# A change to a kernel

A Trainium2 kernel in Tile. Each change is traced through the code before it is run; then its result is given, and at the end why.

## The inputs

From the reference program:

~~~python
D_MODEL = 1024
BATCH = 1
SEQ = 512
DEPTH = 1
GRID_W = 64
CTX_LEN = 256
HEAD_DIM = 64
ROPE_BASE = 10000.0
EPS = 1e-6
BLK = 128
A_HEADS = 8
A_KV_HEADS = 2
WINDOW = 128
SSM_HEADS = 16
SSM_HEADDIM = 64
SSM_INNER = SSM_HEADS * SSM_HEADDIM
SSM_GROUPS = 2
SSM_STATE = 128
SSM_CONV = 3
SSM_CHUNK = 128
SSM_BC = SSM_GROUPS * SSM_STATE
SSM_XBC = SSM_INNER + 2 * SSM_BC
C_HEADS = 8
C_KV_HEADS = 2
D_FF = 2816
FFN_CONV = 3
A_Q_W = A_HEADS * HEAD_DIM
A_KV_W = A_KV_HEADS * HEAD_DIM
C_Q_W = C_HEADS * HEAD_DIM
C_KV_W = C_KV_HEADS * HEAD_DIM
IN_WIDTH = (A_Q_W + 2 * A_KV_W) + (SSM_INNER + SSM_XBC + 2 * SSM_HEADS) + (C_Q_W + 2 * C_KV_W) + 3 * D_MODEL
kernel_name = 'hybrid_swa_ssd_gridattn_convffn_prefix'
_drawn_inputs = setup_inputs
def setup_inputs(seed: int = 0) -> dict:
    key = jax.random.key(seed)
    ks = jax.random.split(key, 32)
    f32 = jnp.float32
    def nrm(k, shape, scale):
        return jax.random.normal(k, shape, f32) * scale
    d = D_MODEL
    dt0 = jnp.exp(jax.random.uniform(ks[11], (DEPTH, 2, SSM_HEADS), f32, math.log(1e-3), math.log(1e-1)))
    return {
        'x': nrm(ks[0], (BATCH, SEQ, d), 1.0),
        'c': nrm(ks[1], (BATCH, d), 1.0),
        'ctx': nrm(ks[2], (BATCH, CTX_LEN, d), 1.0),
        'c_ctx': nrm(ks[3], (d,), 1.0),
        'w_mod': nrm(ks[4], (DEPTH, d, 6 * d), 0.5 * d ** -0.5),
        'b_mod': nrm(ks[5], (DEPTH, 6 * d), 0.02),
        'norm1': 1.0 + nrm(ks[6], (DEPTH, d), 0.05),
        'norm2': 1.0 + nrm(ks[7], (DEPTH, d), 0.05),
        'w_in': nrm(ks[8], (DEPTH, d, IN_WIDTH), d ** -0.5),
        'a_sink': nrm(ks[9], (DEPTH, A_HEADS), 0.5),
        'ssm_conv_w': nrm(ks[10], (DEPTH, SSM_CONV, SSM_XBC), SSM_CONV ** -0.5),
        'ssm_conv_b': nrm(ks[12], (DEPTH, SSM_XBC), 0.02),
        'ssm_A_log': jnp.log(jax.random.uniform(ks[13], (DEPTH, 2, SSM_HEADS), f32, 1.0, 16.0)),
        'ssm_dt_bias': dt0 + jnp.log(-jnp.expm1(-dt0)),
        'ssm_D': 1.0 + nrm(ks[14], (DEPTH, SSM_HEADS), 0.1),
        'ssm_norm': 1.0 + nrm(ks[15], (DEPTH, SSM_INNER), 0.05),
        'c_q_norm': 1.0 + nrm(ks[16], (DEPTH, HEAD_DIM), 0.05),
        'c_k_norm': 1.0 + nrm(ks[17], (DEPTH, HEAD_DIM), 0.05),
        'w_oa': nrm(ks[18], (DEPTH, A_Q_W, d), A_Q_W ** -0.5),
        'w_ob': nrm(ks[19], (DEPTH, SSM_INNER, d), SSM_INNER ** -0.5),
        'w_oc': nrm(ks[20], (DEPTH, C_Q_W, d), C_Q_W ** -0.5),
        'w_out': nrm(ks[21], (DEPTH, d, d), d ** -0.5),
        'ffn_w_up': nrm(ks[22], (DEPTH, d, D_FF), d ** -0.5),
        'ffn_w_gate': nrm(ks[23], (DEPTH, d, D_FF), d ** -0.5),
        'ffn_conv_w': nrm(ks[24], (DEPTH, FFN_CONV, D_FF), FFN_CONV ** -0.5),
        'ffn_conv_b': nrm(ks[25], (DEPTH, D_FF), 0.02),
        'ffn_w_down': nrm(ks[26], (DEPTH, D_FF, d), D_FF ** -0.5),
        'final_norm': 1.0 + nrm(ks[27], (d,), 0.05),
    }
def setup_inputs(seed=0):
    import zlib
    import numpy as np
    out = dict(_drawn_inputs(seed))
    spreads = {}
    factors = {'ctx': 3.911,
     'norm1': 4.273,
     'norm2': 3.5,
     'a_sink': 8.0,
     'ssm_conv_b': 8.0,
     'ssm_D': 200.0,
     'ssm_norm': 6.69,
     'c_q_norm': 8.0,
     'c_k_norm': 8.0,
     'ffn_conv_b': 8.0}
    for name, (base, spread) in spreads.items():
        noise = np.random.default_rng([zlib.crc32(name.encode()), seed]).standard_normal(out[name].shape)
        drawn = base * np.exp(spread * noise) if base else spread * noise
        out[name] = jnp.asarray(drawn.astype(out[name].dtype))
    for name, factor in factors.items():
        out[name] = (out[name] * factor).astype(out[name].dtype)
    return out
~~~

## The kernel

This version passes the check below. Parts that the changes do not touch are left out, as marked.

~~~python
import heapq
from bisect import insort as _insort
import numpy as np
import concourse.bass as bass
import concourse.tile as tile
from concourse import mybir
F32 = mybir.dt.float32
F32R = mybir.dt.float32r
AF = mybir.ActivationFunctionType
ALU = mybir.AluOpType
AX = mybir.AxisListType
PSUM = bass.MemoryType.PSUM
DRAM = bass.MemoryType.DRAM
EPS = 1e-6
NEG = -1.0e30
_COLS = {}
_n = 0
for _name, _w in (("cc", 16), ("norm1", 8), ("norm2", 8), ("ssmn", 8), ("bm1", 16), ("bm2", 16),
                  ("xw", 36), ("xb", 12), ("fw", 66), ("fb", 22), ("sel", 2), ("mhalf", 12)):
    _COLS[_name] = (_n, _n + _w)
    _n += _w
NCOLS = _n
_ROWS = {}
# ... lines 24 to 27 left out
NROWS = _n
_MATS = ["ident", "U", "Lo", "SL", "SU", "ones", "mL", "mR"]
KINDS = list(range(12))
def insort(lst, item):
    _insort(lst, item, key=lambda x: x[0])
class _View:
    def __init__(self, t, ops, sh, lo, hi, dtype):
        self.t, self.ops, self.sh, self.lo, self.hi, self.dtype = t, ops, sh, lo, hi, dtype
    @property
    def shape(self):
        return [self.hi - self.lo] + list(self.sh.shape)
    def _then(self, op, sh, lo=None, hi=None, dtype=None):
        return _View(self.t, self.ops + [op], sh, self.lo if lo is None else lo, self.hi if hi is None else hi, dtype or self.dtype)
    def __getitem__(self, key):
        key = key if isinstance(key, tuple) else (key,)
        if self.t.dram:
            return self._then(("get", key), self.sh)
        lo, hi, _ = key[0].indices(self.hi - self.lo)
        return self._then(("get", key), self.sh[key[1:]], self.lo + lo, self.lo + hi)
    def bitcast(self, dt):
        return self._then(("call", "bitcast", (dt,), {}), self.sh, dtype=dt)
    def unsqueeze(self, d):
        return self._then(("call", "unsqueeze", (d,), {}), np.expand_dims(self.sh, d - 1))
    def broadcast_to(self, shape):
        return self._then(("call", "broadcast_to", (shape,), {}), np.broadcast_to(self.sh, shape[1:]))
    def rearrange(self, pat, **kw):
        def side(x):
            out, grp = [], None
            for w in x.replace("(", " ( ").replace(")", " ) ").split():
                if w == "(":
                    grp = []
                elif w == ")":
                    out.append(grp)
                    grp = None
                elif grp is None:
                    out.append([w])
                else:
                    grp.append(w)
            return out[1:]
        if self.t.dram:
            return self._then(("call", "rearrange", (pat,), kw), self.sh)
        l, r = (side(x) for x in pat.split("->"))
        size = dict(kw)
        for n, grp in zip(self.sh.shape, l):
            known = int(np.prod([size[w] for w in grp if w in size]))
            for w in grp:
                if w not in size:
                    size[w] = n // known
        flat = [w for grp in l for w in grp]
        sh = self.sh.reshape([size[w] for w in flat]).transpose([flat.index(w) for grp in r for w in grp])
        sh = sh.reshape([int(np.prod([size[w] for w in grp])) for grp in r])
        return self._then(("call", "rearrange", (pat,), kw), sh)
    def real(self):
        v = self.t.got
        for op in self.ops:
            v = v[op[1]] if op[0] == "get" else getattr(v, op[1])(*op[2], **op[3])
        return v
    def span(self):
        return self.lo, self.hi, int(self.sh.min()), int(self.sh.max())
class _Tile:
    def __init__(self, pool, shape, dt, tag, bufs, name):
        self.pool, self.shape, self.dt, self.tag, self.bufs, self.name = pool, shape, dt, tag, bufs, name
        self.got, self.ops, self.left = None, [], 0
        self.log = []
        self.dram = pool.kw.get("space") == DRAM
    def make(self):
        self.got = self.pool.got.tile(self.shape, self.dt, tag=self.tag, name=self.name, bufs=self.bufs)
class _Pool:
    def __init__(self, kw, cost):
        self.kw, self.got, self.cm, self.tiles = kw, None, None, []
        self.open = self.close = None
class _Op:
    __slots__ = ("eng", "fn", "dur", "key", "deps", "users", "need", "tiles", "first", "ready", "start", "end", "lat", "got", "what")
class Plan:
    def __init__(self, tc):
        self.tc, self.nc = tc, tc.nc
        self.ops, self.prio, self.side, self.lane, self.n = [], 0, 0, "", 0
        self.queue, self.hold = {}, set()
        self.pools, self.lastpool = [], None
        nc = tc.nc
        self.act, self.dve, self.gps, self.pe, self.sp = (_Eng(self, e, n) for e, n in (
            (nc.scalar, "act"), (nc.vector, "dve"), (nc.gpsimd, "pool"), (nc.tensor, "pe"), (nc.sync, "dma")))
    def op(self, eng, fn, dur, reads, writes, lat=0.0, rmw=False):
        o = _Op()
        o.eng, o.fn, o.dur, o.key, o.lat = eng, fn, dur, (self.prio if eng == "pe" else self.side, len(self.ops)), lat
        o.deps, o.users, o.tiles, o.ready, o.start, o.end = set(self.hold), [], set(), 0.0, None, None
        for views, wr in ((reads, False), (writes, True)):
            for v in views:
                t = v.t
                o.tiles.add(t)
                dram = t.dram
                a, b, c, d = v.span()
                if t.pool.kw.get("space") == PSUM:
                    a, b, c, d = 0, 128, c // 512 * 512, d // 512 * 512 + 511
                keep = []
                for (q, w, s) in t.log:
                    hit = s[0] < b and a < s[1] and s[2] <= d and c <= s[3]
                    if dram:
                        hit = w and not wr
                    if hit and (wr or w):
                        o.deps.add(q)
                    if not (hit and wr and not dram and a <= s[0] and s[1] <= b and c <= s[2] and s[3] <= d):
                        keep.append((q, w, s))
                keep.append((o, wr, (a, b, c, d)))
                t.log = keep
        o.deps.discard(o)
        for t in o.tiles:
            o.deps.add(t.pool.open)
            if not t.ops:
                t.q.append(t)
            t.ops.append(o)
        self.ops.append(o)
        return o
    def pool(self, **kw):
        p = _Pool(kw, None)
        def enter():
            p.cm = self.tc.tile_pool(**kw)
            p.got = p.cm.__enter__()
        p.open = self.op("none", enter, 0.0, [], [])
        if self.lastpool:
            p.open.deps.add(self.lastpool)
        self.lastpool = p.open
        return p
    def shut(self, p):
        o = self.op("none", lambda: p.cm.__exit__(None, None, None), 0.0, [], [])
        for t in p.tiles:
            o.deps.update(t.ops)
        o.deps.add(self.lastpool)
        self.lastpool = o
    def tile(self, p, shape, dt, tag, bufs, lane=None):
        self.n += 1
        lane = self.lane if lane is None else lane
        t = _Tile(p, list(shape), dt, tag, p.kw["bufs"] if bufs is None else bufs, f"{tag}_{self.n}")
        p.tiles.append(t)
        t.q = self.queue.setdefault((id(p), tag, lane), [])
        t.lane = (id(p), tag, lane)
        t.cap = CAPS.get((tag, lane), 99)
        t.grp = (id(p), tag) if (tag, lane) in HOLD else None
        return _View(t, [], np.arange(int(np.prod(shape[1:]))).reshape(shape[1:]) if not t.dram else np.zeros(1, int), 0, shape[0], dt)
    def run(self):
        for o in self.ops:
            o.need = len(o.deps)
            for d in o.deps:
                d.users.append(o)
        for o in self.ops:
            for t in o.tiles:
                t.left += 1
        ready = {e: [] for e in ("act", "dve", "pool", "pe", "dma", "none")}
        free = {e: 0.0 for e in ready}
        used = {}
        order, ev, now, seq = [], [], 0.0, 0
        for o in self.ops:
            if o.need == 0:
                insort(ready[o.eng], (o.key, o))
        while True:
            moved = True
            while moved:
                moved = False
                for e in ready:
                    if not ready[e] or free[e] > now + 1e-9:
                        continue
                    blocked = set()
                    for i, (_, o) in enumerate(ready[e]):
                        fresh = [t for t in o.tiles if t.left > 0 and t.got is None]
                        tags = {}
                        for t in fresh:
                            tags.setdefault((id(t.pool), t.tag), []).append(t)
                        ok = True
                        for g, ts_ in tags.items():
                            if g in blocked or used.get(g, 0) + len(ts_) > ts_[0].bufs:
                                ok = False
                                blocked.add(g)
                            elif any(t not in t.q[:len(ts_)] or used.get(t.lane, 0) >= t.cap or (t.grp and used.get((t.grp, "H"), 0) >= 3) for t in ts_):
                                ok = False
                        if not ok:
                            continue
                        for g, ts_ in tags.items():
                            used[g] = used.get(g, 0) + len(ts_)
                            for t in ts_:
                                t.got = True
                                t.q.remove(t)
                                used[t.lane] = used.get(t.lane, 0) + 1
                                if t.grp:
                                    used[t.grp, "H"] = used.get((t.grp, "H"), 0) + 1
                        del ready[e][i]
                        o.start = now
                        free[e] = now + o.dur
                        o.end = now + o.dur + o.lat
                        seq += 1
                        heapq.heappush(ev, (o.end, seq, 0, o))
                        if o.lat:
                            heapq.heappush(ev, (free[e], seq, 2, None))
                        order.append(o)
                        moved = True
                        break
            if not ev:
                break
            now = ev[0][0]
            while ev and ev[0][0] <= now + 1e-9:
                _, _, kind, o = heapq.heappop(ev)
                if kind == 0:
                    for t in o.tiles:
                        t.left -= 1
                        if t.left == 0:
                            used[(id(t.pool), t.tag)] -= 1
                            used[t.lane] -= 1
                            if t.grp:
                                used[t.grp, "H"] -= 1
                    for u in o.users:
                        u.need -= 1
                        hop = HOP.get((o.eng, u.eng), 0.0)
                        u.ready = max(u.ready, now + hop)
                        if u.need == 0:
                            if u.ready <= now + 1e-9:
                                insort(ready[u.eng], (u.key, u))
                            else:
                                seq += 1
                                heapq.heappush(ev, (u.ready, seq, 1, u))
                elif kind == 1:
                    insort(ready[o.eng], (o.key, o))
        if len(order) != len(self.ops):
            held = {}
            for o in self.ops:
                for t in o.tiles:
                    if t.got and t.left:
                        held.setdefault(t.tag, set()).add((t.lane[2], t.name, t.left, tuple(x.key for x in t.ops if x.end is None)[:3]))
            stuck = [(e, o.key, [(t.tag, t.lane[2]) for t in o.tiles if not t.got]) for e, r in ready.items() for _, o in r[:6]]
            raise RuntimeError(f"the plan stops at {len(order)} of {len(self.ops)} at {now}:\n" + "\n".join(map(str, stuck)) + "\n" + "\n".join(
                f"{k}: {v}" for k, v in held.items() if k in {x[0] for q in stuck for x in q[2]}))
        for o in self.ops:
            for t in o.tiles:
                t.got = None
        for o in order:
            for t in sorted(o.tiles, key=lambda t: t.name):
                if t.got is None:
                    t.make()
            o.got = o.fn()
        self.length = now
HOP = {("dve", "dve"): 0.127, ("act", "act"): 0.13, ("pool", "pool"): 0.1, ("pe", "act"): 0.2, ("pe", "dve"): 0.2, ("act", "pe"): 0.27, ("dve", "pe"): 0.26, ("act", "dve"): 0.142, ("dve", "act"): 0.128,
       ("dve", "pool"): 0.155, ("pool", "dve"): 0.07, ("pool", "act"): 0.08, ("dma", "act"): 0.0, ("dma", "dve"): 0.0, ("dma", "pool"): 0.0,
       ("dma", "pe"): 0.0, ("act", "dma"): 1.24, ("dve", "dma"): 1.22}
CAPS = {("b", k): v for k, v in (("pv", 1), ("tp", 2), ("pg", 2), ("pt", 1), ("fg", 2), ("ft", 1), ("chain", 3), ("mod", 1), ("merge", 3), ("yb", 1), ("dt", 1))}
CAPS["raw", "mod"] = 1
HOLD = {("b", k) for k in ("pv", "pg", "fg", "dt", "mod")}
_RATE = {"act": (0.833, 55.0), "dve": (1.042, 69.0), "pool": (1.9, 70.0)}
class _Eng:
    def __init__(self, plan, real, name):
        self._p, self._r, self._n = plan, real, name
    def __getattr__(self, m):
        def call(*args, **kw):
            vs = [a for a in args if isinstance(a, _View)]
            out = args[0] if args else kw["out"]
            writes = [out] if isinstance(out, _View) else []
            reads = [a for a in args[1:] if isinstance(a, _View)]
            for k, v in kw.items():
                if isinstance(v, _View):
                    (writes if k == "accum_out" else reads).append(v)
            n = max(int(np.prod(a.shape[1:])) for a in vs)
            lat = 0.0
            if self._n == "pe":
                n = int(np.prod(out.shape[1:]))
                if m == "transpose" or args[1].dtype == F32:
                    dur = 107.0 if m == "transpose" else max(400.0, n * 1.667)
                else:
                    dur = max(100.0, n * 0.4205)
                if not kw.get("start", True):
                    reads.append(out)
            elif self._n == "dma":
                side = out if isinstance(out, _View) else args[1]
                other = args[1] if side is out else out
                n = int(np.prod(side.shape if not (isinstance(side, _View) and side.t.dram) else other.shape))
                dur, lat = n * 4 / 360.0, 2200.0
            else:
                rate, fix = _RATE[self._n]
                if self._n == "dve" and m in ("tensor_scalar", "tensor_copy") and not any(a.t.pool.kw.get("space") == PSUM for a in vs):
                    rate = 0.53
                if self._n == "act":
                    fix += 93.0 * sum(isinstance(v, _View) for v in kw.values())
                if self._n == "dve" and m in ("tensor_scalar", "scalar_tensor_tensor"):
                    fix += 62.0 * sum(isinstance(v, _View) for v in args[2:4 if m == "tensor_scalar" else 3])
                if self._n == "pool" and kw.get("op") == ALU.pow:
                    rate, fix = 165.0, 300.0
                if m == "reciprocal":
                    rate = 8.3
                if self._n == "pool" and m == "tensor_scalar":
                    rate = 3.7
                dur = fix + rate * n
            f = getattr(self._r, m)
            res = lambda a: a.real() if isinstance(a, _View) else a
            def fn():
                return f(*[res(a) for a in args], **{k: res(v) for k, v in kw.items()})
            o = self._p.op(self._n, fn, dur / 1e3, reads, writes, lat / 1e3)
            o.what = (m, n)
            return o
        return call
def emit(tc, A, dbg=None):
    P = Plan(tc)
    act, dve, pool, pe, sync = P.act, P.dve, P.gps, P.pe, P.sp
    def T(pl, shape, dt=F32, tag=None, bufs=None, lane=None):
        return P.tile(pl, shape, dt, tag, bufs, lane)
    def DBG(name, ap):
        if dbg is not None and name in dbg:
            sync.dma_start(dbg[name], ap if ap.dtype == F32 else ap.bitcast(F32))
    def split(hi, lo, src, he=None, le=None):
        if he is None or he is act:
            act.activation(hi, src, AF.Copy)
        else:
            he.tensor_copy(hi, src)
        (le or dve).tensor_tensor(lo, src, hi.bitcast(F32), op=ALU.subtract)
    opened = {}
    def openp(name, **kw):
        opened[name] = P.pool(name=name, **kw)
        return opened[name]
    def closep(name):
        P.shut(opened.pop(name))
    def ph(n, lane="", side=None):
        P.prio, P.lane, P.side = n, lane, n if side is None else side
    cst = openp("cst", bufs=1, side="left")
    wp = openp("wp", bufs=3, side="left")
    fil = openp("fil", bufs=5, side="left")
    hp = openp("hp", bufs=1, side="left")
    yp = openp("yp", bufs=1, side="right")
    hcp = openp("hcp", bufs=1, side="right")
    psb = openp("psb", bufs=4, space=PSUM)
    psS = openp("psS", bufs=2, space=PSUM)
    dr = openp("dr", bufs=1, space=DRAM)
    def bank(shape=(128, 512), lane=None):
        return T(psb, list(shape), F32, "b", lane=lane)
    def S2(shape=(128, 1024)):
        return T(psS, list(shape), F32, "S")
    def ftile(shape=(128, 512), dt=F32):
        return T(fil, list(shape), dt, "f")
    def wchunk(src, le=None):
        raw = T(wp, [128, 1024], F32, "raw", bufs=3)
        sync.dma_start(raw, src)
        hi = T(wp, [128, 1024], F32R, "whi")
        lo = T(wp, [128, 1024], F32R, "wlo")
        split(hi, lo, raw, le=le)
        return hi, lo
    cols = T(cst, [128, NCOLS], F32, "cols")
    sync.dma_start(cols, A["cols"])
    mats = T(cst, [128, len(_MATS), 128], F32, "mats")
    sync.dma_start(mats, A["mats"])
    rows = T(cst, [128, NROWS], F32, "rows")
    cs = T(cst, [128, 2, 4, 64], F32, "cs")
    def col(name, i=None, j=None):
        a, b = _COLS[name]
        if i is None:
            return cols[:, a:b]
        return cols[:, a + i:a + (i + 1 if j is None else j)]
    def row(name):
        a, b = _ROWS[name]
        return rows[:, a:b]
    M = {n: mats[:, i, :] for i, n in enumerate(_MATS)}
    ident = M["ident"]
    def rstd(out, ss, n, scale):
        dve.tensor_scalar(out, ss, scale, EPS, op0=ALU.mult, op1=ALU.add)
        pool.tensor_tensor(out, out, col("mhalf", 0, n), op=ALU.pow)
    p0 = openp("p0", bufs=1, side="left")
    sch = T(p0, [128, 16], F32, "sch")
    dve.tensor_scalar(sch, col("cc"), 0.5, None, op0=ALU.mult)
    sct = T(p0, [128, 16], F32, "sct")
    act.activation(sct, sch, AF.Tanh)
    sc = T(cst, [128, 16], F32, "sc")
    dve.scalar_tensor_tensor(sc, sct, 1.0, sch, op0=ALU.add, op1=ALU.mult)
    cp = T(p0, [128, 8, 4], F32R, "cp")
    scv = sc.rearrange("p (v k) -> p k v", v=2)
    act.activation(cp[:, :, 0:4:2], scv, AF.Copy)
    dve.tensor_tensor(cp[:, :, 1:4:2], scv, cp[:, :, 0:4:2].bitcast(F32), op=ALU.subtract)
    xs = []
    ss = T(p0, [128, 6], F32, "ss")
    rs = T(p0, [128, 6], F32, "rs")
    for b in range(6):
        xt = T(p0, [128, 1024], F32, "x", bufs=6)
        sync.dma_start(xt, A["x"][b * 128:(b + 1) * 128] if b < 4 else A["ctx"][(b - 4) * 128:(b - 3) * 128])
        xs.append(xt)
    sync.dma_start(rows, A["rows"])
    sync.dma_start(cs, A["cs"])
    for b in range(6):
        jk = T(p0, [128, 1024], F32, "jk")
        act.activation(jk, xs[b], AF.Square, accum_out=ss[:, b:b + 1])
        if b == 3:
            rstd(rs[:, 0:4], ss[:, 0:4], 4, 1.0 / 1024)
        if b == 5:
            rstd(rs[:, 4:6], ss[:, 4:6], 2, 1.0 / 1024)
    for b in range(6):
        dve.tensor_scalar(xs[b], xs[b], rs[:, b:b + 1], None, op0=ALU.mult)
    pc = S2((128, 16, 2))
    for n in range(4):
        pr = bank((128, 512))
        for kp in range(4):
            whi, wlo = wchunk(A["w_m1"][n * 4 + kp])
            for j in range(2):
                k = kp * 2 + j
                for w in (whi, wlo):
                    pe.matmul(pr[0:4], cp[:, k], w[:, j * 512:(j + 1) * 512], start=(k == 0 and w is whi), stop=(k == 7 and w is wlo))
        rw = T(p0, [4, 512], F32, "rw")
        act.activation(rw, pr[0:4], AF.Copy)
        for j in range(4):
            pe.matmul(pc[:, n * 4 + j], rw[:, j * 128:(j + 1) * 128], col("sel")[0:4], start=True, stop=True)
    md = T(p0, [128, 16, 2], F32, "md")
    dve.tensor_tensor(md, pc, col("bm1").unsqueeze(2).broadcast_to([128, 16, 2]), op=ALU.add)
    a1 = T(p0, [128, 8, 2], F32, "a1")
    dve.scalar_tensor_tensor(a1, md[:, 8:16], 1.0, col("norm1").unsqueeze(2).broadcast_to([128, 8, 2]), op0=ALU.add, op1=ALU.mult)
    xT = T(p0, [128, 8, 768], F32, "xT")
    for k in range(8):
        p = bank()
        for b in range(4):
            pe.transpose(p[:, b * 128:(b + 1) * 128], xs[b][:, k * 128:(k + 1) * 128], ident)
        act.activation(xT[:, k, 0:512], p, AF.Copy)
        p = bank((128, 256))
        for b in range(2):
            pe.transpose(p[:, b * 128:(b + 1) * 128], xs[4 + b][:, k * 128:(k + 1) * 128], ident)
        act.activation(xT[:, k, 512:768], p, AF.Copy)
    hh = T(hp, [128, 8, 512], F32R, "hh")
    hl = T(hp, [128, 8, 512], F32R, "hl")
    ch = T(hcp, [128, 8, 256], F32R, "ch")
    cl = T(hcp, [128, 8, 256], F32R, "cl")
    for k in range(8):
        for v, o, w, dh, dl in ((0, 0, 512, hh, hl), (1, 512, 256, ch, cl)):
            t = xT[:, k, o:o + w]
            dve.tensor_scalar(t, t, a1[:, k, v:v + 1], md[:, k, v:v + 1], op0=ALU.mult, op1=ALU.add)
            split(dh[:, k], dl[:, k], t)
    DBG("hT", xT)
    closep("p0")
    def tok(tb, k):
        if tb < 4:
            return hh[:, k, tb * 128:(tb + 1) * 128], hl[:, k, tb * 128:(tb + 1) * 128]
        return ch[:, k, (tb - 4) * 128:(tb - 3) * 128], cl[:, k, (tb - 4) * 128:(tb - 3) * 128]
    def mm3(out, sh, sl, mh, ml, start, stop):
        pe.matmul(out, sh, mh, start=start, stop=False)
        pe.matmul(out, sh, ml, start=False, stop=False)
        pe.matmul(out, sl, mh, start=False, stop=stop)
    def gemm_fm(out, ws, mh, ml, n0, n1, start=True, stop=True):
        nk = len(ws)
        for k, (sh, sl) in enumerate(ws):
            mm3(out, sh, sl, mh[:, k, n0:n1], ml[:, k, n0:n1], start and k == 0, stop and k == nk - 1)
    def wk(c, nk=8, off=0):
        return [(c[0][:, off + k * 128:off + (k + 1) * 128], c[1][:, off + k * 128:off + (k + 1) * 128]) for k in range(nk)]
    def gemm_tm(out, chs, tb, width, per):
        for k in range(8):
            c = chs[k // per]
            o = (k % per) * width
            sh, sl = tok(tb, k)
            mm3(out, sh, sl, c[0][:, o:o + width], c[1][:, o:o + width], k == 0, k == 7)
    att = openp("att", bufs=1, side="left")
    def bc(ap, dim, shape):
        return ap.unsqueeze(dim).broadcast_to(shape)
# ... lines 476 to 480 left out
    def rope(dst, src, br, qk, tb, nh):
        n = 2 * nh * 64
        t = [T(att, [128, 512], F32, f"t{i}")[:, 0:n] for i in (1, 2)]
        v4 = lambda x: x.rearrange("p (a h d) -> p a h d", a=2, h=nh)
        for j in range(2):
            tb2 = tabs[:, qk, j, tb:tb + 2] if br == 0 else cs[:, j, tb:tb + 2]
            dve.tensor_tensor(v4(t[j]), v4(src), bc(tb2, 2, [128, 2, nh, 64]), op=ALU.mult)
        d, t1, t2 = (x.rearrange("p (h e d) -> p h e d", e=2, d=32) for x in (dst, t[0], t[1]))
        dve.tensor_tensor(d[:, :, 0], t1[:, :, 0], t2[:, :, 1], op=ALU.subtract)
        dve.tensor_tensor(d[:, :, 1], t1[:, :, 1], t2[:, :, 0], op=ALU.add)
    def headnorm(src, nh2, n):
        sq = T(att, [128, 512], F32, "t1")[:, 0:n]
        act.activation(sq, src, AF.Square)
        s = T(att, [128, 16], F32, "hs", bufs=2)
        dve.reduce_sum(s[:, 0:nh2], sq.rearrange("p (h d) -> p h d", d=64), axis=AX.X)
        rstd(s[:, 0:nh2], s[:, 0:nh2], nh2, 1.0 / 64)
        o = src
        dve.tensor_tensor(o.rearrange("p (h d) -> p h d", d=64), src.rearrange("p (h d) -> p h d", d=64), bc(s[:, 0:nh2], 2, [128, nh2, 64]), op=ALU.mult)
        return o
    def kv_proj(br):
        chs = [wchunk(A["w_kv"][br * 2 + i], pool) for i in range(2)]
        V = T(att, [128, 6, 2, 128], F32R, "V")
# ... lines 503 to 558 left out
    def att_unit(br, u, V, kT, qT, y32):
        for hd in range(4):
            head = u * 4 + hd
            a, b = (slice(0, 64), slice(64, 128)) if hd % 2 == 0 else (slice(64, 128), slice(0, 64))
            for q0 in (0, 2):
                pts = []
                for qb in (q0, q0 + 1):
                    S = S2()
# ... lines 567 to 600 left out
                for gi, kts in enumerate(groups):
# ... lines 602 to 612 left out
                    for j, kt in enumerate(kts):
                        for w, pw in enumerate((phi, plo)):
                            last = pe.matmul(pv[:, c0:c1], V[:, kt, u], pw[:, j, c0:c1], start=(gi == 0 and j == 0 and w == 0), stop=(gi == 2 and j == n - 1 and w == 1))
                tm = T(att, [128, 256], F32, "tm")
                act.activation(tm[a], pv[b], AF.Copy)
                dve.tensor_tensor(y32[a, head // 2, q0 * 128:(q0 + 2) * 128], pv[a], tm[a], op=ALU.add)
            if head == 6:
                mark.append(last)
    xsc = T(dr, [6, 128, 1024], F32, "xsc")
    bsc = T(dr, [6, 128, 256], F32, "bsc")
# ... lines 623 to 625 left out
    def halves(name, n):
        t = T(cst, [128, n], F32, name + "h")
        dve.tensor_scalar(t, col(name), 0.5, None, op0=ALU.mult)
        return t
    xwh, xbh = halves("xw", 36), halves("xb", 12)
    def conv_silu(out, p, w, b, acc):
        n = p.shape[-1]
        act.activation(acc, p, AF.Identity, bias=b, scale=w[1])
        dve.scalar_tensor_tensor(acc[:, 1:n], p[:, 0:n - 1], w[0], acc[:, 1:n], op0=ALU.mult, op1=ALU.add)
        dve.scalar_tensor_tensor(acc[:, 0:n - 1], p[:, 1:n], w[2], acc[:, 0:n - 1], op0=ALU.mult, op1=ALU.add)
        act.activation(out, acc, AF.Tanh)
        dve.scalar_tensor_tensor(out, out, 1.0, acc, op0=ALU.add, op1=ALU.mult)
# ... lines 638 to 726 left out
    def z_part():
        for n in range(4):
            chs = [wchunk(A["w_z"][n * 2 + i], pool) for i in range(2)]
            for pr in range(2):
                p = bank((128, 2, 256), lane="fg")
                for t in range(2):
                    gemm_tm(p[:, t], chs, pr * 2 + t, 256, 4)
                th = ftile((128, 2, 256))
                act.activation(th, p, AF.Tanh, scale=0.5)
                dve.scalar_tensor_tensor(th, th, 1.0, p, op0=ALU.add, op1=ALU.mult)
                sync.dma_start(zsc[pr * 2:pr * 2 + 2, :, n * 256:(n + 1) * 256].rearrange("t p c -> p t c"), th)
# ... lines 738 to 806 left out
    def v864(t):
        return t.rearrange("p (h d) -> p h d", d=64)
    for g in range(2):
# ... lines 810 to 820 left out
        H = [None, None]
        seen = set()
        for i in range(6):
            for d in range(2):
                c = orders[d][i]
                hs = slice(d * 16 + g * 8, d * 16 + g * 8 + 8)
                if c < 4:
# ... lines 828 to 833 left out
                    eb = bc(eac[:, c, hs], 2, [128, 8, 64])
                    if c not in seen:
                        dve.tensor_tensor(ya, v864(py), eb, op=ALU.mult)
                        seen.add(c)
# ... lines 838 to 865 left out
    def scan_g(g):
# ... lines 867 to 876 left out
        for c in range(4):
# ... lines 878 to 889 left out
            for q in range(2):
# ... lines 891 to 897 left out
                E = T(ss2, [128, 4, 128], F32, "E")
                act.activation(E, pseg, AF.Exp)
                W = T(ss2, [128, 4, 128], F32, "W")
# ... lines 901 to 921 left out
    def merge(br, gi, w, yt, first, nrm=None):
        wc = None
        for m in range(8):
# ... lines 925 to 928 left out
            p = bank()
            if nrm is None:
                if m % 2 == 0:
                    wc = wchunk(A[w][m // 2])
# ... lines 933 to 939 left out
            else:
                t = ftile()
                dve.scalar_tensor_tensor(t, tg, 1.0, p, op0=ALU.add, op1=ALU.mult)
                if nrm is not None:
                    dve.tensor_tensor(t, t, nrm, op=ALU.mult)
                (pool if nrm is None else dve).tensor_tensor(m32[:, m], m32[:, m], t, op=ALU.add)
            if nrm is not None:
                split(mT[0][:, m], mT[1][:, m], m32[:, m])
    for g in range(2):
# ... lines 949 to 1002 left out
    def wo_done(tb, n, p):
        sl = slice(n * 512, (n + 1) * 512)
        t = ftile()
        dve.tensor_tensor(t, p, g1[:, sl], op=ALU.mult)
        dve.tensor_tensor(x2[:, tb, sl], x2[:, tb, sl], t, op=ALU.add)
# ... lines 1008 to 1070 left out
    r3 = T(cst, [128, 4], F32, "r3")
    def down_mm(p, tb, c, fs, first, last):
        for i, f in enumerate(fs):
            mm3(p, ah[:, f, tb * 128:(tb + 1) * 128], al[:, f, tb * 128:(tb + 1) * 128], c[0][:, i * 512:(i + 1) * 512], c[1][:, i * 512:(i + 1) * 512], first and i == 0, last and i == len(fs) - 1)
    def down_done(tb, n, p):
        sl = slice(n * 512, (n + 1) * 512)
        t = ftile()
        dve.tensor_tensor(t, p, g2[:, sl], op=ALU.mult)
        dve.tensor_tensor(x2[:, tb, sl], x2[:, tb, sl], t, op=ALU.add)
        jk = ftile()
        act.activation(jk, x2[:, tb, sl], AF.Square, accum_out=s3[:, tb, n:n + 1])
# ... lines 1082 to 1105 left out
def lay_out(x, c, ctx, c_ctx, w_mod, b_mod, norm1, norm2, w_in, a_sink, ssm_conv_w, ssm_conv_b, ssm_A_log, ssm_dt_bias,
# ... lines 1107 to 1110 left out
    def fm(w):
        K, N = w.shape
        return ctgs(w.reshape(K // 128, 128, N // 128, 128).transpose(2, 1, 0, 3)).reshape(N // 128, 128, K)
    def tm(w, width):
        K, N = w.shape
        kk = 1024 // width
        v = w.reshape(K // 128 // kk, kk, 128, N // width, width).transpose(3, 0, 2, 1, 4)
        return ctgs(v).reshape(-1, 128, 1024)
    W = np.asarray(w_in)[0]
    perm = np.concatenate([np.arange(0, 64, 2), np.arange(1, 64, 2)])
    def heads(w):
        K, N = w.shape
        return w.reshape(K, N // 64, 64)[:, :, perm].reshape(K, N)
# ... lines 1124 to 1127 left out
    A = {}
# ... lines 1129 to 1151 left out
    def put(name, v):
        a, b = _COLS[name]
        cols[:v.shape[0], a:b] = v
# ... lines 1155 to 1173 left out
    A["cs"] = ctgs(np.tile(np.stack([np.cos(ang), np.sin(ang)]).astype(f32), 2).reshape(2, 4, 128, 64).transpose(2, 0, 1, 3))
# ... lines 1175 to 1181 left out
def kernel(**inputs):
    import concourse.bacc as _bacc
    from concourse.bass_utils import run_bass_kernel_spmd as _run
    A = lay_out(**{k: np.asarray(v) for k, v in inputs.items()})
    nc = _bacc.Bacc("TRN2", target_bir_lowering=False, num_devices=1)
    arrays, args = {}, {}
    for name, a in A.items():
        arrays[f"in_{name}"] = a
        args[name] = nc.dram_tensor(f"in_{name}", a.shape, mybir.dt.from_np(a.dtype), kind="ExternalInput").ap()
    args["out"] = nc.dram_tensor("out_0", (512, 1024), F32, kind="ExternalOutput").ap()
# ... lines 1192 to 1196 left out
~~~

## The check

Each version is built for the chip and then run in the instruction-level simulator with its race detector on. The run must end, and the outputs must be finite and agree with the reference within bounds. A version can fail by a data race, a semaphore race, a deadlock, NaN or inf, wrong values, a read of memory that it has not written, or a refusal by the build. The simulator fills memory that was never written with NaN and refuses most reads of bytes that still belong to an earlier tile. Tile gives a tile its slot at its first write; tiles of one tag take their slots in the order in which the code first writes them, while other ready work may be reordered; a deadlock over slots is found when the kernel is built. The race detector takes semaphore waits and drains, with what follows from them, as order. Queue order serves between TensorE's matmuls and transposes, except in the row-tile case below; on another engine it does not order a compute instruction's write after an earlier compute instruction's read, whatever the distance. It also counts as data races, when nothing orders them, two engines on one PSUM bank and 32-partition quadrant, reads included; two matmuls from different row tiles of one tiling mode into one bank and quadrant; and two Pool instructions in which different Q7 cores both read or both write the same 16 partitions, the cores being counted from each operand's start partition. A wait on an engine's compute instruction covers its earlier compute instructions. Most reads of SBUF or PSUM bytes last written under another tensor's name are refused, padding included.

## Change 1, to the kernel above

~~~diff
--- before.py
+++ after.py
@@ -257,11 +257,17 @@
         for o in self.ops:
             for t in o.tiles:
                 t.got = None
+        last = {}
         for o in order:
             for t in sorted(o.tiles, key=lambda t: t.name):
                 if t.got is None:
                     t.make()
             o.got = o.fn()
+            if o.eng != "none":
+                q = last.get(o.eng)
+                if q is not None:
+                    self.tc.add_manual_dep(q.got.ins, o.got.ins.name, mybir.DependencyInfo(mybir.DependencyClass.NoSync, mybir.DependencyReason.DATA), reason="order")
+                last[o.eng] = o
         self.length = now
 HOP = {("dve", "dve"): 0.127, ("act", "act"): 0.13, ("pool", "pool"): 0.1, ("pe", "act"): 0.2, ("pe", "dve"): 0.2, ("act", "pe"): 0.27, ("dve", "pe"): 0.26, ("act", "dve"): 0.142, ("dve", "act"): 0.128,
        ("dve", "pool"): 0.155, ("pool", "dve"): 0.07, ("pool", "act"): 0.08, ("dma", "act"): 0.0, ("dma", "dve"): 0.0, ("dma", "pool"): 0.0,
~~~

### Trace

1. The diff has one file and one region, the emission loop at the end of `Plan.run`.
 - `last = {}`: a new Python dict, keyed by engine name.
 - After `o.got = o.fn()`, for every op with `o.eng != "none"`, `self.tc.add_manual_dep(q.got.ins, o.got.ins.name, ... NoSync ... DATA ...)` adds an edge between the engine's previous emitted op and this one.
 - `last[o.eng] = o` moves the pointer on.
 - No tile, tag, bank, shape, pool or explicit semaphore is touched, and no instruction is added or removed.

2. First trips by hand. Early entries of `order` are the pool openings with `eng == "none"`, which are skipped. The first "dma" op is a `sync.dma_start` such as the one to `cols`: `q` is None, no edge, `last["dma"]` is set. The next "dma" op gives an edge between the two loads. The first "dve" op, `dve.tensor_scalar(sch, col("cc"), 0.5, ...)`, has no predecessor; the second gets an edge with it. In the middle, a `pe.matmul` gets an edge with the previous PE op. The last output DMA gets an edge with the DMA before it. Each engine ends as one chain.

3. Does every op with an edge have `.got.ins`? The printed calls to `P.op` outside `_Eng` are `enter` and the lambda in `shut`, both "none". All others come from `_Eng.__getattr__`, whose `fn` returns `f(...)`, the builder's instruction handle. `_Op.__slots__` holds `"got"`, and `q.got` was set on an earlier trip. No None is reached on the printed lines.

4. Is `last` shadowed? `last = pe.matmul(...)` in `att_unit` is a local of another function, and `down_mm` has its own parameter `last`. The new dict belongs to `run`. The name does not clash.

5. Can the chains contradict the data dependencies? `order.append(o)` occurs only when `o.need` has reached 0, which happens after all of `o.deps` ended. So `order` is topological over the plan's dependencies, and Tile records its own dependencies from instructions emitted in that same order. Read as earlier before later, every chain edge points forward in emission order, as does every data edge. Forward edges close no cycle.

6. Can the chains deadlock over slots? The plan starts a fresh tile only if `used.get(g, 0) + len(ts_) > ts_[0].bufs` is false, and `used` drops only at `t.left == 0`, when all accessors have ended and stand earlier in `order`. Take tag "b" with `bufs=4`: the fifth bank's first write is emitted after all accessors of one earlier bank. For the earliest unissued instruction in `order`, its predecessors on its engine are issued, its data producers are issued, and earlier tiles that it needs released have no accessor left. It can always proceed. The same holds for "S" with 2 and "raw" with 3.

7. Do the pools join the chains? The "none" ops carry no edge, yet `o.deps.update(t.ops)` in `shut` and `lastpool` keep their emission place. Closing `p0` still follows every accessor.

8. Which argument is the predecessor? The call puts `q.got.ins` first, the earlier op, and `o.got.ins.name` second. Read as an edge from an earlier instruction to a later one, this agrees with step 5. If the first argument were the dependent one, each op would wait for its successor; the pair `act.activation(xT...)`, then later dependent work, would close cycles and the build would find them. The parameter names read most plainly as the former, but the printed code has no second call to settle it. This remains the main risk.

9. Does NoSync remove a wait? Consecutive DVE ops in `conv_silu` write and then read `acc`; the Trainium skill's VectorE page states that the pipeline drain does not make a same-engine read-after-write safe. The data edge Tile tracks by access history is separate from the manual edge, and the hunk deletes none. Only a builder that replaced the stronger edge would race there; no printed line does so.

10. Values: arithmetic, operands and PSUM `start`/`stop` flags are unchanged. PE accumulation into `pr` or `p` keeps its order through `reads.append(out)`. NaN and unwritten reads have no new source.

11. Lines left out, such as parts of `kernel` and `scan_g`, might hold other ops; the verdict does not rest on them. The riskiest new access is the edge call itself, closed by `order.append(o)` after `o.need` reaches 0, so that edges run forward. The forecast is a pass, with a build-time cycle from reversed arguments as the chief alternative.

Verdict before the run: it passes the check (chance of passing: 57 in 100).

### Result

The version deadlocked.

~~~text
DeadlockException: Deadlock detected!
  line 1198, in kernel: with tile.TileContext(nc) as tc:
~~~

## Trying a fix

Step 8 named this fault. The message stops at line 1198, where `TileContext` closes and schedules. `q.got.ins`, passed first, becomes the dependent instruction, so each op waits for its successor, against the data edges. A repair must make `o` depend on `q`, leaving the chain in place.

~~~diff
--- before.py
+++ after.py
@@ -267,5 +267,5 @@
                 q = last.get(o.eng)
                 if q is not None:
-                    self.tc.add_manual_dep(q.got.ins, o.got.ins.name, mybir.DependencyInfo(mybir.DependencyClass.NoSync, mybir.DependencyReason.DATA), reason="order")
+                    self.tc.add_manual_dep(o.got.ins, q.got.ins.name, mybir.DependencyInfo(mybir.DependencyClass.NoSync, mybir.DependencyReason.DATA), reason="order")
                 last[o.eng] = o
         self.length = now
~~~

With the two handles exchanged, every manual edge makes the later op depend on the earlier one, so it agrees with the data edges and with the order in which the plan frees slots. The chain then closes no cycle. The remaining risks are a NoSync edge that weakens a tracked data edge on the same pair, which would show as a race, and a slot wait inside Tile that the plan does not model. Both seem smaller than the reversed edge. Chance of passing: 84 in 100.

The patched version passed the check.

The run confirms the exchange of the two handles: the build orders the instructions and the check finds no race. It does not test each edge by itself, and the patched version was not run on a chip. The patch cures the fault and keeps the whole change, one chain per engine in plan order. Any reordering given up is what the change itself set out to fix, and no other printed line makes this call.

## Why change 1 failed

The rule is that in `add_manual_dep` the instruction passed first waits, and the name passed second is what it waits for. It follows from the two results, since the two versions differ in that order alone; the call's form does not by itself say which side waits.

Before the change no manual edge existed on these lines. The order that had to be kept came from the dependencies that Tile tracks, and in those a later instruction waits for an earlier one. On ScalarE, `act.activation(out, acc, AF.Tanh)` in `conv_silu` needs, through the two VectorE updates of `acc`, the activation that first wrote `acc`, so a chain in which that earlier activation waits for the later one closes a cycle.

On a chip. The build stops while the instructions are being ordered, so no program exists and nothing reaches a chip.

The trace in hindsight. Step 8 asked the deciding question, which argument is the predecessor, and even wrote the true outcome for the other reading. It then settled for "The parameter names read most plainly as the former". That reading was assumed, and steps 5, 6 and 11 rest on it: "every chain edge points forward", "It can always proceed" and "so that edges run forward" hold only for the argument order of the patched version.

The asymmetry of the call was a hint left unused. The first argument is an instruction and the second only a name, which fits a record kept on the dependent instruction of whom it waits for. The printed code has no second call, so the hint was no proof. The chance of 57 reflected the doubt stated in step 8, but the verdict of a pass was wrong.

Step 8's own example, `act.activation(xT...)`, named no closing pair, while the two ScalarE activations on `acc` in `conv_silu` give one that can be worked through. Of the deciding steps, 3 and 7 hold.

To carry over. When a change adds manual dependencies to an instruction scheduler, establish which argument is the one that waits before trusting the names, and try both readings on one producer and consumer pair of a single engine: the reversed reading closes a cycle with the data dependency.
